# Placement of the slot-matrix transposes in the first visits of the mixture-of-experts loop

A Trainium2 kernel in Tile, reviewed for correctness before it was run.

## The reference

~~~python
import jax, jax.numpy as jnp
from jax import lax
import numpy as np
D_MODEL = 1024
BATCH = 1
SEQ = 256
DEPTH = 1
GRID_W = 64
CTX_LEN = 256
N_HEADS_M = 4
HEAD_DIM_M = 128
W_M = N_HEADS_M * HEAD_DIM_M
N_HEADS_H = 4
HEAD_DIM_H = 128
W_H = N_HEADS_H * HEAD_DIM_H
CONV_K = 3
CHUNK_M = 64
CHUNK_H = 32
N_EXPERTS = 32
TOP_K = 4
D_EXPERT = D_MODEL
SWIGLU_LIMIT = 7.0
SWIGLU_ALPHA = 1.702
MOE_BLOCK = 256
EPS = 1e-6
SPLIT_SIZES = (2 * W_M, W_M, W_M, W_H, W_H, W_H, 2 * W_H, D_MODEL, D_MODEL, 4 * N_HEADS_M)
SPLIT_POINTS = tuple(np.cumsum(SPLIT_SIZES)[:-1].tolist())
N_IN = int(sum(SPLIT_SIZES))
kernel_name = 'hybrid_mlstm_hgrn2_moe_dit'
def rmsnorm(x, w):
    xf = x.astype(jnp.float32)
    y = xf * lax.rsqrt(jnp.mean(xf * xf, axis=-1, keepdims=True) + EPS)
    return (y * w.astype(jnp.float32)).astype(x.dtype)
def head_norm(o, w, dtype):
    B, H, T, d = o.shape
    y = o * lax.rsqrt(jnp.mean(o * o, axis=-1, keepdims=True) + EPS) * w.astype(jnp.float32).reshape(H, 1, d)
    return y.transpose(0, 2, 1, 3).reshape(B, T, H * d).astype(dtype)
def ada_mod(cvec, w, b):
    return jnp.split(jax.nn.silu(cvec) @ w + b, 6, axis=-1)
def modulate(x, shift, scale):
    return x * (1 + scale[:, None, :]) + shift[:, None, :]
def split_heads(a, H):
    B, T, W = a.shape
    return a.reshape(B, T, H, W // H).transpose(0, 2, 1, 3)
def short_conv(a, w, rows, cols):
    B, T, C = a.shape
    y = lax.conv_general_dilated(a.reshape(B, rows, cols, C), w[:, :, None, :].astype(a.dtype), (1, 1), 'SAME',
                                 dimension_numbers=('NHWC', 'HWIO', 'NHWC'), feature_group_count=C)
    return y.reshape(B, T, C)
def to_chunks(a, L):
    B, H, T = a.shape[:3]
    return jnp.moveaxis(a.reshape(B, H, T // L, L, *a.shape[3:]), 2, 0)
def from_chunks(a):
    NC, B, H, L = a.shape[:4]
    return jnp.moveaxis(a, 0, 2).reshape(B, H, NC * L, *a.shape[4:])
def mlstm_scan(q, k, v, ig, lf, state0, with_output):
    L = CHUNK_M
    mask = jnp.tril(jnp.ones((L, L), bool))
    xs = tuple(to_chunks(a, L) for a in (q, k, v, ig, lf))
    def step(carry, inp):
        C, n, m = carry
        qc, kc, vc, ic, fc = inp
        b = jnp.cumsum(fc, axis=-1)
        bL = b[..., -1]
        logw = bL[..., None] - b + ic
        m_new = jnp.maximum(bL + m, jnp.max(logw, axis=-1))
        w = jnp.exp(logw - m_new[..., None])
        decay = jnp.exp(bL + m - m_new)
        C_new = decay[..., None, None] * C + jnp.einsum('bhs,bhsv,bhsd->bhvd', w, vc, kc)
        n_new = decay[..., None] * n + jnp.einsum('bhs,bhsd->bhd', w, kc)
        if not with_output:
            return (C_new, n_new, m_new), None
        logD = jnp.where(mask, b[..., :, None] - b[..., None, :] + ic[..., None, :], -jnp.inf)
        m_inter = b + m[..., None]
        m_t = jnp.maximum(jnp.max(logD, axis=-1), m_inter)
        s = jnp.einsum('bhtd,bhsd->bhts', qc, kc) * jnp.exp(logD - m_t[..., None])
        inter = jnp.exp(m_inter - m_t)
        num = jnp.einsum('bhts,bhsv->bhtv', s, vc) + inter[..., None] * jnp.einsum('bhtd,bhvd->bhtv', qc, C)
        den = jnp.sum(s, axis=-1) + inter * jnp.einsum('bhtd,bhd->bht', qc, n)
        h = num / jnp.maximum(jnp.abs(den), jnp.exp(-m_t))[..., None]
        return (C_new, n_new, m_new), h
    state, h = lax.scan(step, state0, xs)
    return (from_chunks(h) if with_output else None), state
def hgrn_scan(q, k, i, lf, S0, with_output):
    L = CHUNK_H
    mask = jnp.tril(jnp.ones((L, L), bool))
    xs = tuple(to_chunks(a, L) for a in (q, k, i, lf))
    def step(S, inp):
        qc, kc, ic, fc = inp
        A = jnp.cumsum(fc, axis=2)
        AL = A[:, :, -1]
        S_new = jnp.exp(AL)[..., None] * S + jnp.einsum('bhsd,bhsv->bhdv', kc * jnp.exp(AL[:, :, None] - A), ic)
        if not with_output:
            return S_new, None
        diff = jnp.where(mask[:, :, None], A[:, :, :, None, :] - A[:, :, None, :, :], -jnp.inf)
        s = jnp.einsum('bhtsd,bhsd->bhts', qc[:, :, :, None, :] * jnp.exp(diff), kc)
        o = jnp.einsum('bhts,bhsv->bhtv', s, ic) + jnp.einsum('bhtd,bhdv->bhtv', qc * jnp.exp(A), S)
        return S_new, o
    S, o = lax.scan(step, S0, xs)
    return (from_chunks(o) if with_output else None), S
def flip_t(a, d):
    return jnp.flip(a, axis=2) if d else a
def bidir(scan_fn, lat_dirs, ctx_dirs, state0, ctx_out):
    outs_l, outs_c = [], []
    for d in range(2):
        hc, st = scan_fn(*[flip_t(a, d) for a in ctx_dirs[d]], state0, ctx_out)
        hl, _ = scan_fn(*[flip_t(a, d) for a in lat_dirs[d]], st, True)
        outs_l.append(flip_t(hl, d))
        if ctx_out:
            outs_c.append(flip_t(hc, d))
    return outs_l[0] + outs_l[1], (outs_c[0] + outs_c[1] if ctx_out else None)
def mixer_features(h, w_in, b_in, conv_w, lb, rows, cols):
    B, T, _ = h.shape
    f32 = jnp.float32
    p = h @ w_in + b_in
    mqk, mv, mo, hq, hi, hg, hf, ga, gb, mg = jnp.split(p, SPLIT_POINTS, axis=-1)
    mq, mk = jnp.split(jax.nn.silu(short_conv(mqk, conv_w, rows, cols)), 2, axis=-1)
    mq = split_heads(mq, N_HEADS_M).astype(f32) * HEAD_DIM_M ** -0.5
    mk = split_heads(mk, N_HEADS_M).astype(f32)
    mv = split_heads(mv, N_HEADS_M).astype(f32)
    mg = mg.astype(f32).reshape(B, T, 4, N_HEADS_M).transpose(2, 0, 3, 1)
    m_dirs = [(mq, mk, mv, mg[d], jax.nn.log_sigmoid(mg[2 + d])) for d in range(2)]
    hq = split_heads(jax.nn.silu(hq), N_HEADS_H).astype(f32)
    hi = split_heads(hi, N_HEADS_H).astype(f32)
    z = hf.astype(f32).reshape(B, T, 2, W_H)
    h_dirs = []
    for d in range(2):
        lb_d, zd = lb[d], z[:, :, d]
        logf = jnp.logaddexp(jnp.log(lb_d), jnp.log1p(-lb_d) + jax.nn.log_sigmoid(zd))
        kk = (1 - lb_d) * jax.nn.sigmoid(-zd)
        h_dirs.append((hq, split_heads(kk, N_HEADS_H), hi, split_heads(logf, N_HEADS_H)))
    return m_dirs, h_dirs, (mo, hg, ga, gb)
def merge_branches(mo_h, hg_h, gates, m_norm, h_norm, w_pa, w_pb, w_out, dtype):
    mo, hg, ga, gb = gates
    a = head_norm(mo_h, m_norm, dtype) * jax.nn.sigmoid(mo)
    b = head_norm(hg_h, h_norm, dtype) * jax.nn.silu(hg)
    y = jax.nn.sigmoid(ga) * (a @ w_pa) + jax.nn.sigmoid(gb) * (b @ w_pb)
    return y @ w_out
def token_mixer(hl, hc, w_in, b_in, conv_w, lb, m_norm, h_norm, w_pa, w_pb, w_out, ctx_out):
    B, S, _ = hl.shape
    rows = S // GRID_W
    lm, lh, lg = mixer_features(hl, w_in, b_in, conv_w, lb, rows, GRID_W)
    cm, ch, cg = mixer_features(hc, w_in, b_in, conv_w, lb, 1, hc.shape[1])
    f32 = jnp.float32
    m_state0 = (jnp.zeros((B, N_HEADS_M, HEAD_DIM_M, HEAD_DIM_M), f32),
                jnp.zeros((B, N_HEADS_M, HEAD_DIM_M), f32), jnp.zeros((B, N_HEADS_M), f32))
    h_state0 = jnp.zeros((B, N_HEADS_H, HEAD_DIM_H, HEAD_DIM_H), f32)
    ml, mc = bidir(mlstm_scan, lm, cm, m_state0, ctx_out)
    gl, gc = bidir(hgrn_scan, lh, ch, h_state0, ctx_out)
    yl = merge_branches(ml, gl, lg, m_norm, h_norm, w_pa, w_pb, w_out, hl.dtype)
    yc = merge_branches(mc, gc, cg, m_norm, h_norm, w_pa, w_pb, w_out, hc.dtype) if ctx_out else None
    return yl, yc
def moe_ffn(h, w_router, b_router, w_gu, b_gu, w_dn, b_dn):
    B, T, D = h.shape
    f32 = jnp.float32
    xf = h.reshape(B * T, D)
    N = B * T
    logits = xf.astype(f32) @ w_router.astype(f32) + b_router.astype(f32)
    top_v, top_e = lax.top_k(logits, TOP_K)
    wts = jax.nn.softmax(top_v, axis=-1)
    e_flat = top_e.reshape(-1)
    tok_flat = jnp.repeat(jnp.arange(N, dtype=jnp.int32), TOP_K)
    order = jnp.argsort(e_flat)
    se, stok, sw = e_flat[order], tok_flat[order], wts.reshape(-1)[order]
    counts = jnp.bincount(e_flat, length=N_EXPERTS)
    pcounts = (counts + MOE_BLOCK - 1) // MOE_BLOCK * MOE_BLOCK
    start = jnp.cumsum(counts) - counts
    pend = jnp.cumsum(pcounts)
    pstart = pend - pcounts
    dest = pstart[se] + jnp.arange(N * TOP_K) - start[se]
    P = -(-N * TOP_K // MOE_BLOCK) * MOE_BLOCK + N_EXPERTS * MOE_BLOCK
    n_blocks = P // MOE_BLOCK
    ptok = jnp.full((P,), N, jnp.int32).at[dest].set(stok)
    pw = jnp.zeros((P,), f32).at[dest].set(sw)
    block_e = jnp.minimum(jnp.searchsorted(pend, jnp.arange(n_blocks) * MOE_BLOCK, side='right'), N_EXPERTS - 1)
    xb = jnp.concatenate([xf, jnp.zeros((1, D), xf.dtype)])[ptok].reshape(n_blocks, MOE_BLOCK, D)
    def expert_block(args):
        xblk, e = args
        gate, up = jnp.split(xblk @ w_gu[e] + b_gu[e], 2, axis=-1)
        gate = jnp.minimum(gate, SWIGLU_LIMIT)
        up = jnp.clip(up, -SWIGLU_LIMIT, SWIGLU_LIMIT)
        act = (up + 1) * gate * jax.nn.sigmoid(SWIGLU_ALPHA * gate)
        return act @ w_dn[e] + b_dn[e]
    yb = lax.map(expert_block, (xb, block_e)).reshape(P, D)
    y = jax.ops.segment_sum(yb * pw[:, None].astype(yb.dtype), ptok, num_segments=N + 1)[:N]
    return y.reshape(B, T, D)
def setup_inputs(seed: int = 0) -> dict:
    key = jax.random.key(seed)
    ks = jax.random.split(key, 32)
    nrm = jax.random.normal
    D, F, E, H = D_MODEL, D_EXPERT, N_EXPERTS, N_HEADS_M
    i_bias = 0.1 * nrm(ks[10], (DEPTH, 2, H))
    f_bias = 3.0 + 3.0 * jax.random.uniform(ks[11], (DEPTH, 2, H))
    b_in = jnp.concatenate([0.02 * nrm(ks[12], (DEPTH, N_IN - 4 * H)),
                            jnp.concatenate([i_bias, f_bias], axis=1).reshape(DEPTH, 4 * H)], axis=-1)
    return {
        'x': nrm(ks[0], (BATCH, SEQ, D)),
        'c': nrm(ks[1], (BATCH, D)),
        'ctx': nrm(ks[2], (BATCH, CTX_LEN, D)),
        'c_ctx': nrm(ks[3], (D,)),
        'w_ada': 0.5 * D ** -0.5 * nrm(ks[4], (DEPTH, D, 6 * D)),
        'b_ada': 0.02 * nrm(ks[5], (DEPTH, 6 * D)),
        'norm_mix_pre': 1.0 + 0.05 * nrm(ks[6], (DEPTH, D)),
        'norm_mix_post': 1.0 + 0.05 * nrm(ks[7], (DEPTH, D)),
        'norm_ffn_pre': 1.0 + 0.05 * nrm(ks[8], (DEPTH, D)),
        'norm_ffn_post': 1.0 + 0.05 * nrm(ks[9], (DEPTH, D)),
        'w_in': D ** -0.5 * nrm(ks[13], (DEPTH, D, N_IN)),
        'b_in': b_in,
        'conv_w': (CONV_K * CONV_K) ** -0.5 * nrm(ks[14], (DEPTH, CONV_K, CONV_K, 2 * W_M)),
        'lb_raw': 0.1 * nrm(ks[15], (DEPTH + 1, 2, W_H)),
        'm_norm': 1.0 + 0.05 * nrm(ks[16], (DEPTH, W_M)),
        'h_norm': 1.0 + 0.05 * nrm(ks[17], (DEPTH, W_H)),
        'w_pa': W_M ** -0.5 * nrm(ks[18], (DEPTH, W_M, D)),
        'w_pb': W_H ** -0.5 * nrm(ks[19], (DEPTH, W_H, D)),
        'w_out': D ** -0.5 * nrm(ks[20], (DEPTH, D, D)),
        'w_router': D ** -0.5 * nrm(ks[21], (DEPTH, D, E)),
        'b_router': 0.01 * nrm(ks[22], (DEPTH, E)),
        'w_gu': D ** -0.5 * nrm(ks[23], (DEPTH, E, D, 2 * F)),
        'b_gu': 0.02 * nrm(ks[24], (DEPTH, E, 2 * F)),
        'w_dn': F ** -0.5 * nrm(ks[25], (DEPTH, E, F, D)),
        'b_dn': 0.02 * nrm(ks[26], (DEPTH, E, D)),
    }
def reference(x, c, ctx, c_ctx, w_ada, b_ada, norm_mix_pre, norm_mix_post, norm_ffn_pre, norm_ffn_post,
              w_in, b_in, conv_w, lb_raw, m_norm, h_norm, w_pa, w_pb, w_out,
              w_router, b_router, w_gu, b_gu, w_dn, b_dn):
    lb_all = jnp.cumsum(jax.nn.softmax(lb_raw.astype(jnp.float32), axis=0), axis=0)
    for l in range(DEPTH):
        last = l == DEPTH - 1
        sh1, sc1, g1, sh2, sc2, g2 = ada_mod(c, w_ada[l], b_ada[l])
        csh1, csc1, cg1, csh2, csc2, cg2 = ada_mod(c_ctx[None, :], w_ada[l], b_ada[l])
        hl = modulate(rmsnorm(x, norm_mix_pre[l]), sh1, sc1)
        hc = modulate(rmsnorm(ctx, norm_mix_pre[l]), csh1, csc1)
        yl, yc = token_mixer(hl, hc, w_in[l], b_in[l], conv_w[l], lb_all[l], m_norm[l], h_norm[l],
                             w_pa[l], w_pb[l], w_out[l], not last)
        x = x + g1[:, None, :] * rmsnorm(yl, norm_mix_post[l])
        hl = modulate(rmsnorm(x, norm_ffn_pre[l]), sh2, sc2)
        x = x + g2[:, None, :] * rmsnorm(moe_ffn(hl, w_router[l], b_router[l], w_gu[l], b_gu[l], w_dn[l], b_dn[l]),
                                         norm_ffn_post[l])
        if not last:
            ctx = ctx + cg1[:, None, :] * rmsnorm(yc, norm_mix_post[l])
            hc = modulate(rmsnorm(ctx, norm_ffn_pre[l]), csh2, csc2)
            ctx = ctx + cg2[:, None, :] * rmsnorm(
                moe_ffn(hc, w_router[l], b_router[l], w_gu[l], b_gu[l], w_dn[l], b_dn[l]), norm_ffn_post[l])
    return x
_drawn_inputs = setup_inputs
def setup_inputs(seed=0):
    import zlib
    import numpy as np
    out = dict(_drawn_inputs(seed))
    spreads = {}
    factors = {'norm_ffn_post': 3.786, 'lb_raw': 8.0, 'b_router': 4.083, 'b_gu': 8.0, 'b_dn': 8.0}
    for name, (base, spread) in spreads.items():
        noise = np.random.default_rng([zlib.crc32(name.encode()), seed]).standard_normal(out[name].shape)
        drawn = base * np.exp(spread * noise) if base else spread * noise
        out[name] = __import__('jax').numpy.asarray(drawn.astype(out[name].dtype))
    for name, factor in factors.items():
        out[name] = (out[name] * factor).astype(out[name].dtype)
    return out
~~~

## The kernel before

This version passed the check below.

Parts that the change does not touch are left out, as marked.

~~~python
from contextlib import ExitStack
import concourse.bass as bass
import concourse.tile as tile
from concourse import mybir
from concourse._compat import with_exitstack
F32 = mybir.dt.float32
F32R = mybir.dt.float32r
BF = mybir.dt.bfloat16
I32 = mybir.dt.int32
U32 = mybir.dt.uint32
AF = mybir.ActivationFunctionType
OP = mybir.AluOpType
AX = mybir.AxisListType
PSUM = bass.MemoryType.PSUM
P = 128
D = 1024
KB = 8
T = 256
NTOK = 512
HM = 4
E = 32
CAP = 64
EPS = 1e-6
BIG = 30000.0
NEG = -1e30
LEVELS = (64, 32, 16, 8, 4, 2, 1)
NTERM = 11
MQ, MK, MV, MO = 0, 512, 1024, 1536
HQ, HI, HG, HF = 2048, 2560, 3072, 3584
GA, GB, MG = 4608, 5632, 6656
C_ID, C_TRI, C_IOT, C_ROW, C_CM = 0, 128, 256, 320, 352
C_LM = C_CM + 256
NCONST = C_LM + NTERM * 32
# ... lines 34 to 54 left out
def layer_kernel(ctx: ExitStack, tc, x, ctxt, w_ada, b_ada, n_mix_post, n_ffn_post, w_in, b_in, w_pa, w_pb, w_out,
# ... lines 56 to 64 left out
    def pool(name, space=None, stack=ctx):
        kw = {} if space is None else {"space": space}
        return stack.enter_context(tc.tile_pool(name=name, bufs=1, reuse_waits="tile", **kw))
# ... lines 68 to 71 left out
    ident = cp.tile([P, P], F32, name="ident")
    tri = cp.tile([P, P], BF, name="tri")
    onb = cp.tile([P, P], BF, name="onb")
    idb = cp.tile([P, P], BF, name="idb")
    iot = cp.tile([P, CAP], F32, name="iot")
    ecol = cp.tile([P, E], F32, name="ecol")
    wr_sb = cp.tile([P, KB, E], F32, name="wr_sb")
    s2c = cp.tile([P, KB], F32, name="s2c")
    a2c = cp.tile([P, KB], F32, name="a2c")
    br_sb = cp.tile([P, E], F32, name="br_sb")
    eps = cp.tile([P, 1], F32, name="eps")
    bgu = cp.tile([P, 512], F32, name="bgu")
    yss = cp.tile([P, 16], F32, name="yss")
    nwt = [cp.tile([P, w], F32, name=f"nwt{i}") for i, w in enumerate((1,) * 12 + (16,) * 2 + (2,) * 4)]
    one1 = cp.tile([P, 1], F32, name="one1")
# ... lines 87 to 89 left out
    B_ADA, N_PRE, B_IN, N_FFN = 0, 48, 56, 108
    CONV, LB, MN, HN, COND = 0, 72, 88, 92, 96
    g2n = keep.tile([P, D], F32, name="g2n")
    xr = keep.tile([P, 4 * D], F32, name="xr")
    x1, h2 = (xr[:, i * 2 * D:(i + 1) * 2 * D].rearrange("p (c d) -> p c d", c=2) for i in range(2))
    hmh = keep.tile([P, 4 * 512], F32, name="hmh")
# ... lines 96 to 99 left out
    psm = pst.enter_context(tc.tile_pool(name="psm", bufs=1, space=PSUM, side="right", reuse_waits="tile"))
# ... lines 101 to 103 left out
    ada_sb = ctx.enter_context(tc.tile_pool(name="fa", bufs=1, side="right", reuse_waits="tile")).tile(
        [P, 2, 512], F32, name="ada_sb")
    rpool = lambda name, stack: stack.enter_context(tc.tile_pool(name=name, bufs=1, side="right", reuse_waits="tile"))
    fxh = rpool("fxh", ctx)
    fx, ringr, ring0, ring1, fs = (rpool(n, front) for n in ("fx", "ringr", "ring0", "ring1", "fs"))
    cols = fs.tile([P, 116], F32, name="cols")
    cols2 = fs.tile([P, 112], F32, name="cols2")
    xl = fx.tile([P, KB, NTOK], F32R, name="xl")
    xh = fxh.tile([P, KB, NTOK], F32R, name="xh", tag="c8")
    fps = ExitStack()
    fp = pool("fp", stack=fps)
    qT = fp.tile([P, HM, T], F32, name="qT")
    kT = fp.tile([P, HM, NTOK], F32, name="kT")
    img = [fp.tile([P, 6, 66], F32, name=f"img{i}") for i in range(2)]
    img += [a.rearrange("p (r w) -> p r w", w=66) for a in (g2n[:, 0:396], xr[:, 14 * T:14 * T + 396])]
    cim = [fp.tile([P, 258], F32, name="cim"), g2n[:, 400:658]]
    msk = fp.tile([P, NCONST - C_CM], F32, name="msk")
    cmask = msk[:, 0:256].rearrange("p (d t) -> p d t", d=2)
    lmask = msk[:, 256:].rearrange("p (n t) -> p n t", t=32)
    mgb = fp.tile([P, 2], F32, name="mgb")
    wmg = fp.tile([P, KB, 16], F32, name="wmg")
    bvi = fp.tile([P, 2, 512], F32, name="bvi")
    shc = fp.tile([P, 2, KB], F32, name="shc")
    scc = fp.tile([P, 2, KB], F32, name="scc")
    lb = fp.tile([P, 8], F32, name="lb")
    olb = fp.tile([P, 8], F32, name="olb")
    nb = fp.tile([P, 8], F32, name="nb")
    ss = fp.tile([P, 4], F32, name="ss")
    cs = fp.tile([P, KB, 32], F32, name="cs")
    csig = fp.tile([P, 16], F32, name="csig")
    msum = fp.tile([P, 4, 2], F32, name="msum")
    def raw_tile():
        return ringr.tile([P, 2048], F32, name="w", tag="w", bufs=2)
    hg1 = ExitStack()
    hg2 = ExitStack()
    hqT = hg2.enter_context(tc.tile_pool(name="hqs", bufs=1, side="right", reuse_waits="tile")).tile([P, HM, T], F32, name="hqT")
    st = ExitStack()
    sp = pool("sp", stack=st)
    rows = sp.tile([P, 3 * P + 2], F32, name="rows")
# ... lines 143 to 145 left out
    def ada_cols(i):
        t = sp.tile([P, KB, 512], F32, name="aw", tag="aw", bufs=2)
# ... lines 148 to 170 left out
    def mm_bank():
        banks.append("mm" if len(banks) % 3 < 2 or ada_runs else "am")
        return pmm.tile([P, 512], F32, name="mm", tag=banks[-1], bufs=2 if banks[-1] == "mm" else 1)
# ... lines 174 to 182 left out
    def split_tiles():
        n_split[0] += 1
        return [(ring0, ring1)[n_split[0] % 2].tile([P, 2048], F32R, name="wp", tag=t) for t in ("wh", "wl")]
# ... lines 186 to 197 left out
    def columns():
        tcol = psm.tile([P, 2, 116], F32, name="tcol", tag="tr", bufs=1)
# ... lines 200 to 249 left out
    def tokens_T(toks, chunks=(0, 1)):
        for i in chunks:
            for g in range(2):
                tp = psm.tile([P, 4, P], F32, name="tp", tag="A", bufs=2)
# ... lines 254 to 277 left out
    NF = 3
    fw = []
    def load_w(i):
        hl_ = split_tiles() if i < 2 else [sp.tile([P, 2048], F32R, name=n) for n in ("w2h", "w2l")]
        fw.append([a.rearrange("p (k f) -> p k f", k=KB) for a in [win((HQ, HQ + 256, MQ)[i])(None if i < 2 else sp.tile([P, 2048], F32, name="w2"))] + hl_])
# ... lines 283 to 286 left out
    def ada_a(i):
        bank = psm.tile([P, 512], F32, name="ada", tag="O", bufs=1)
# ... lines 289 to 293 left out
    def ada_b(i, between=lambda: None):
        mt = psm.tile([P, 4, P], F32, name="mt", tag="tr", bufs=1)
# ... lines 296 to 319 left out
    w3p = sp.tile([P, 2, 2048], F32R, name="w3p", tag="aw", bufs=2)
# ... lines 321 to 407 left out
    def silu_hq():
        for j in range(2):
            q2 = hqT[:, 2 * j:2 * j + 2]
            sg = hq_.tile([P, 2, T], F32, name="sg", tag="sg", bufs=1)
# ... lines 412 to 440 left out
    def hgrn_head(h):
        q = hqT[:, h]
        rl = (h, 4 + h)
        A = hq_.tile([P, 2, T], F32, name="A", tag="A_", bufs=1)
        nc.vector.tensor_tensor_scan(A[:, 0], scm[0], lf[rl[0]][:, 0:T], 0.0, OP.mult, OP.add)
        nc.vector.tensor_tensor_scan(A[:, 1, ::-1], scm[1][:, ::-1], lf[rl[1]][:, 0:T][:, ::-1], 0.0, OP.mult, OP.add)
        G = hq_.tile([P, 2, T], F32, name="G", tag="G_", bufs=1)
# ... lines 448 to 455 left out
        X = xr[:, 0:14 * T].rearrange("p (d l t) -> p d l t", d=2, t=T)
        Y = hq_.tile([P, 2, 4, P], F32, name="Y", tag="Y", bufs=1)
        q2 = q.rearrange("p (c t) -> p c t", c=2)
        ks = hq_.tile([P, T], F32, name="ks", tag="ks", bufs=1)
# ... lines 460 to 492 left out
        tr = psm.tile([P, 2, 2, P], F32, name="trh", tag="tr", bufs=1)
# ... lines 494 to 496 left out
        kt = hq_.tile([P, 2, 2, P], F32, name="kt", tag="kt", bufs=1)
# ... lines 498 to 500 left out
        so = psm.tile([P, 2, P], F32, name="so", tag="O", bufs=1)
# ... lines 502 to 504 left out
        s0 = hq_.tile([P, 2, P], F32, name="s0", tag="s0", bufs=1)
# ... lines 506 to 519 left out
        pt = hq_.tile([P, 4, P], F32, name="pt", tag="pt", bufs=1)
        nc.scalar.activation(pt, pts, AF.Identity)
        for ch in range(2):
            db = psm.tile([P, NTERM, 32], F32, name="db", tag="A", bufs=2)
# ... lines 524 to 531 left out
            dm = hq_.tile([P, NTERM, 32], F32, name="dm", tag="dm", bufs=1)
            nc.vector.tensor_mul(dm, db, lmask)
            ds_ = hq_.tile([P, 32], F32, name="ds_", tag="ds_", bufs=2)
# ... lines 535 to 539 left out
        for ch in range(2):
            o = psm.tile([P, P], F32, name="ho_", tag="O", bufs=1)
# ... lines 542 to 575 left out
    M = {}
    def mlstm_pool():
# ... lines 578 to 581 left out
        for n in ("gi", "gf", "ga", "gb"):
            M[n] = mp.tile([R36, NTOK], F32, name=n + "_", tag=n + "_")
        M["gcol"] = mp.tile([P, 8, R36], F32, name="gcol")
    def gates():
# ... lines 586 to 589 left out
        wz = mp.tile([P, KB, P], F32R, name="wz", tag="wt0")
        wzl = mp.tile([P, KB, P], F32R, name="wzl", tag="wt1")
# ... lines 592 to 624 left out
        tg = psm.tile([P, 8, R36], F32, name="tg", tag="tr", bufs=1)
# ... lines 626 to 630 left out
    def silu_qk():
        while convs:
            convs.pop(0)()
        sg = hq_.tile([P, 2, NTOK], F32, name="csg", tag="Y")
# ... lines 635 to 657 left out
    def mlstm_head(h):
        mp = M["mp"]
        sA = psm.tile([P, 2, T], F32, name="sA", tag="A", bufs=2)
        sB = psm.tile([P, 2, T], F32, name="sB", tag="tr", bufs=1)
# ... lines 662 to 666 left out
        nx = mp.tile([P, 2, 3, P], F32, name="nx", tag="nx", bufs=1)
# ... lines 668 to 672 left out
        W = []
        for d in range(2):
            wt = mp.tile([P, 7, P], F32, name="wt", tag=f"wt{d}", bufs=1)
# ... lines 676 to 691 left out
        for tch in range(2):
            o = psm.tile([P, 2, P + 1], F32, name="mo_", tag="O", bufs=1)
# ... lines 694 to 702 left out
            den = mp.tile([P, 2], F32, name="den", tag="den", bufs=2)
            dn2 = mp.tile([P, 2], F32, name="dn2", tag="dn2", bufs=2)
# ... lines 705 to 714 left out
    L = {}
    def late_pool():
        hg2.close()
        L["stack"] = ExitStack()
        lp = L["pool"] = L["stack"].enter_context(tc.tile_pool(name="late", bufs=1, side="right", reuse_waits="tile"))
        M["nm"] = rpool("nmp", M["stack"]).tile([P, 2, HM, T], F32, name="nm")
        L["aT"] = lp.tile([P, 2, 2, HM, T], F32R, name="aT")
        L["moh"] = lp.tile([P, 2, HM, T], F32, name="gmoh")
        L["mo"], L["hg"] = L["moh"][:, 0], L["moh"][:, 1]
        L["ga"], L["gb"] = (xr[:, i * 2 * D:(i + 1) * 2 * D].rearrange("p (k t) -> p k t", t=T) for i in range(2))
        L["g1n"] = lp.tile([P, D], F32, name="g1n")
        L["hj"] = ada_sb[:, 0]
    def ada_rest():
# ... lines 728 to 730 left out
        for hf in range(2):
            b = pmm.tile([P, 512], F32, name="am", tag="am", bufs=1)
# ... lines 733 to 740 left out
    def router_columns():
        t = psm.tile([P, 4, P], F32, name="s2t", tag="tr", bufs=1)
# ... lines 743 to 748 left out
        b = psm.tile([P, E], F32, name="sbp", tag="tr", bufs=1)
# ... lines 750 to 753 left out
    def ada_rows():
# ... lines 755 to 758 left out
        for i, dst, vec in ((0, L["g1n"], n_mix_post[0]), (3, g2n, n_ffn_post[0])):
            nc.sync.dma_start(dst, bass.AP(tensor=dr.tensor, offset=dr.offset + 1024 * i, ap=[[0, P], [1, D]]))
            nrm = M["mp"].tile([P, D], F32, name="nrm", tag="wt1")
# ... lines 762 to 805 left out
    def head_norms():
# ... lines 807 to 825 left out
        for i, (src, gate, nrm) in enumerate(((h_m, gmo, MN), (h_h, ghg, HN))):
            for h in range(HM):
                tr = psm.tile([P, 2, P], F32, name="tra", tag="A", bufs=2)
# ... lines 829 to 848 left out
    def small_loads():
# ... lines 850 to 853 left out
        tmp = hq_.tile([P, 352], F32, name="tmp", tag="Y")
# ... lines 855 to 875 left out
    v_sb = pool("vp", stack=vps).tile([P, 4, HM, P + 1], F32, name="v_sb")
    hp = pool("hp", stack=hg1)
    lfs = [hp.tile([P, 4, NTOK], F32, name=f"lf{i}") for i in range(2)]
    kks = hp.tile([P, 4, NTOK], F32, name="kks")
    lf = [lfs[(r % 4) // 2][:, 2 * (r // 4) + r % 2] for r in range(8)]
    kk = [kks[:, 2 * (r // 4) + r % 2] for r in range(8)]
    hq_ = hg2.enter_context(tc.tile_pool(name="hq_", bufs=1, side="right", reuse_waits="tile"))
    nc.gpsimd.memset(v_sb[:, :, :, P:P + 1], 1.0)
    hi_sb = hq_.tile([P, 4, 512], F32, name="hi_sb")
    scm = [hq_.tile([P, T], F32, name=f"scm{d}") for d in range(2)]
    cons1 = hq_.tile([P, T], F32, name="cons1")
# ... lines 887 to 891 left out
    pts = px.tile([P, 4, P], F32, name="pts", tag="xp")
# ... lines 893 to 895 left out
    NR = 9
    order = [0, 1, 2, 8, 6, 5, 4, 7, 3]
    n_chunk = [0]
    NE = 4
    turn = [(e + E // 2) % E for e in range(E)]
    HV = 12
    HD = 3
    EH = turn[HV]
    def chunk(dtype=F32):
        n_chunk[0] += 1
        i = order[(n_chunk[0] - 1) % len(order)]
        return (wr1 if i < 3 else wr2 if i < 8 else fxh).tile([P, 4096], dtype, name="wc", tag=f"c{i}")
# ... lines 908 to 943 left out
    for i, u in enumerate(units[1:], 1):
# ... lines 945 to 948 left out
        for j, blk in enumerate(u[1](*cur)):
# ... lines 950 to 956 left out
            for f, *args in load_at.get((i, j), ()):
                if not gu_first:
# ... lines 959 to 964 left out
                    hn_ = rl.tile([P, 2 * D], F32, name="hn")
# ... lines 966 to 1102 left out
    lg = rl.tile([P, 2, E], F32, name="lg")
    top = rl.tile([P, 2, 8], F32, name="top")
    idx = rl.tile([P, 2, 8], U32, name="idx")
    idf = rl.tile([P, 2, 8], F32, name="idf")
    mbf = rl.tile([P, 2, E], BF, name="mbf")
    R = rl.tile([P, 2, E], F32, name="R")
    cnt = rl.tile([P, E], I32, name="cnt")
    cmax = rl.tile([P, 1], I32, name="cmax")
    eq = hmh[:, 1792:2048].rearrange("p (c j e) -> p c j e", c=2, j=4)
    oh0, oh1 = (hmh[:, c:c + CAP].bitcast(BF).rearrange("p (c s) -> p c s", c=2) for c in (1024, 1088))
    oh0f, oh1f, oh2f = (ada_sb[:, 0, i * P:(i + 1) * P].rearrange("p (c s) -> p c s", c=2) for i in range(3))
    hb = [hb0, hb1, hb2]
    big = hmh[:, 1152:1216].rearrange("p (c e) -> p c e", c=2)
    lgs = [None, None]
    def turned(ch, g):
        tr = psm.tile([P, 4, P], F32, name="trr", tag="A", bufs=2)
# ... lines 1119 to 1121 left out
    def logits(ch):
        lT = psm.tile([P, P], F32, name="lT", tag="O", bufs=1)
# ... lines 1124 to 1128 left out
    def logits_back(ch, lT):
        l_sb = trT[:, ch * P:(ch + 1) * P]
        nc.scalar.copy(l_sb, lT)
        lgs[ch] = psm.tile([P, 4, E], F32, name="lgs", tag="tr", bufs=1)
# ... lines 1133 to 1144 left out
    def bias(u, e, n=CAP, sel=None, gs=None, bank=None):
        G = P // n
        W = D // G
        p_, t = (((pb, "pg"), (pb, "pu")) if n == CAP else ((pb, "dn"), (pm, "sc")))[u]
        if bank is None:
            bank = p_.tile([P, 512], F32, name=t, tag=t, bufs=1 + (t == "sc"))[:, 0:W]
# ... lines 1151 to 1214 left out
    rk = psm.tile([P, 3, E], F32, name="rk", tag="O", bufs=1)
    xp = px.tile([P, KB, CAP], F32, name="xp", tag="xp")
# ... lines 1217 to 1236 left out
    for i in range(3, 8):
        wr2.tile([P, 4096], F32, name="wc", tag=f"c{i}")
    rt = mo = rpool("rt", moe)
    scr_ = rt.tile([P, 2048], F32, name="scr")
    scr = [scr_[:, i * 512:i * 512 + 512] for i in range(4)]
    tw = rt.tile([P, 2, 4], F32, name="tw")
    tsm = rt.tile([P, 2], F32, name="tsm")
    shape = [P, 2, 4, E]
    wsel = rl.tile([P, 2, E], F32, name="wsel")
# ... lines 1246 to 1248 left out
    emi = rl.tile([P, E], I32, name="emi")
    Rv = rl.tile([P, 2, E + 1], F32, name="Rv")
    wv = rl.tile([P, 2, E + 1], F32, name="wv")
    pk = rl.tile([P, P], F32, name="pk")
# ... lines 1253 to 1299 left out
    exchanged(wv, wsel)
    for oh, ohf in ((oh0, oh0f), (oh1, oh1f)):
        nc.vector.tensor_copy(oh, ohf)
    show("R", R.rearrange("p a b -> p (a b)"))
    show("wsel", wsel.rearrange("p a b -> p (a b)"))
    pst.close()
    pm = moe.enter_context(tc.tile_pool(name="pm", bufs=1, space=PSUM, side="right", reuse_waits="tile"))
    acc = h2
    hm4 = [hmh[:, i * 512:(i + 1) * 512] for i in range(4)]
    wT4 = wT.rearrange("p (c j e) -> p c j e", c=2, j=4)
    def weights_T():
        wtp = pm.tile([P, T], F32, name="wtp", tag="sc", bufs=2)
        for ch in range(2):
            nc.tensor.transpose(wtp[:, ch * P:(ch + 1) * P], wT4[:, ch].rearrange("p j e -> p (j e)"), ident)
        nc.vector.tensor_copy(wT, wtp)
    def bias_mm(q_, bank):
        b = bank.rearrange("p (c f) -> p c f", c=2)
        ps_ = slice(32 * q_, 32 * q_ + 32)
        for ch in range(2):
            nc.tensor.matmul(b[:, ch], wT[ps_, ch * P:(ch + 1) * P], bdn[ps_], start=True, stop=True)
        return b
    def sum_bias(q_, b):
        dst = acc[:, :, 256 * q_:256 * q_ + 256]
        nc.vector.tensor_add(dst, dst, b)
    def load_gus(e, last=False):
        gu = []
        while len(gu) < 4:
            t, part_ = load_gu(e, len(gu), False)
            if last:
                part_(0)
                part_(1)
            else:
                part_(0, 2)
            gu.append(t)
        return gu
    def load_dns(e, last=False):
        return [load_dn(e, i, 1 if last and i else 4) for i in range(2)]
    def selection(col, n=CAP, R=Rv):
        oh = mo.tile([P, 2, n], BF, name="oh", tag="oh", bufs=2)
        for ch in range(2):
            nc.vector.tensor_scalar(oh[:, ch], iot[:, 0:n], R[:, ch, col:col + 1], None, op0=OP.is_equal)
        return oh
    def gather(oh, n=CAP, at=0):
        xp = px.tile([P, KB, n], F32, name="xp", tag="xp")
        for k in range(KB):
            i = 0
            for ch in range(2):
                for part in hb:
                    nc.tensor.matmul(xp[:, k], part[:, ch, k * P:(k + 1) * P], oh[:, ch], start=(i == 0), stop=(i == 5))
                    i += 1
        if n < CAP:
            xg = scr[3][:, 0:KB * n].rearrange("p (k c) -> p k c", k=KB)
        else:
            xg = hm4[at % 2].rearrange("p (k c) -> p k c", k=KB)
        modulated(xg, xp)
        return xg
    def slots(oh, n=CAP):
        op_ = pm.tile([P, T], BF, name="op_", tag="ot")
        for ch in range(2):
            for g in range(P // n):
                nc.tensor.transpose(op_[n * g:n * g + n, ch * P:(ch + 1) * P], oh[:, ch], idb)
        ohT = mo.tile([P, T], F32R, name="ohT", tag=f"ohT{n}", bufs=2 if n == CAP else 1)
        nc.vector.tensor_copy(ohT, op_)
        return ohT
    def products(banks, gu, xg, ks, n=CAP):
        G = P // n
        W = D // G
        for k in ks:
            rows_ = gu[k // 2][k % 2] if type(gu[k // 2]) is list else gu[k // 2][:, k % 2]
            for u in range(2):
                for g in range(G):
                    c0 = D * u + W * g
                    nc.tensor.matmul(banks[u][n * g:n * g + n, :], xg[:, k], rows_[:, c0:c0 + W],
                                     start=False, stop=(k == KB - 1), skip_group_check=True)
    def gated(banks, n=CAP, last=False):
        W = D * n // P
        g, u, s = [a[:, 0:W] for a in scr[0:3]]
        cut = (lambda a, i: a.rearrange("p (q j) -> p q j", j=4)[:, :, 2 * i:2 * i + 2]) if last else lambda a, i: a
        for i in range(1 + last):
            g_, s_ = cut(g, i), cut(s, i)
            nc.vector.tensor_scalar(g_, cut(banks[0], i), 7.0, None, op0=OP.min)
            nc.scalar.activation(s_, g_, AF.Sigmoid, scale=1.702)
        for i in range(1 + last):
            g_, u_, s_ = cut(g, i), cut(u, i), cut(s, i)
            nc.vector.tensor_scalar(u_, cut(banks[1], i), 7.0, -7.0, op0=OP.min, op1=OP.max)
            nc.vector.scalar_tensor_tensor(u_, u_, 1.0, g_, op0=OP.add, op1=OP.mult)
            nc.vector.tensor_mul(u_, u_, s_)
        return u
    def act_steps(u, n=CAP, parts=2):
        G = P // n
        J = KB // G
        aT_ = hm4[2][:, 0:J * P].rearrange("p (j g c) -> p j g c", j=J, g=G)
        tp = pm.tile([P, J, G, n], F32, name="tpa", tag="tpa")
        for i in range(parts):
            js = range(i * J // parts, (i + 1) * J // parts)
            for j in js:
                u_ = u[:, j::4] if n == CAP else u[:, j * P:(j + 1) * P]
                nc.tensor.transpose(tp[:, j].rearrange("p g c -> p (g c)"), u_, ident)
            js = slice(js[0], js[-1] + 1)
            nc.scalar.activation(aT_[:, js], tp[:, js], AF.Identity)
            yield aT_
    def act_T(u, n=CAP):
        return next(act_steps(u, n, 1))
    ys = [mo.tile([P, 512], F32R, name=f"ys{i}") for i in range(2)]
    def two_parts(b):
        nc.scalar.copy(ys[0], b)
        nc.vector.tensor_sub(ys[1], b, ys[0].bitcast(F32))
    def down(dn, aT_, tag="dn"):
        b = pb.tile([P, 512], F32, name="dnl", tag=tag)
        for g in range(2):
            for j in range(4):
                for hf in range(2):
                    nc.tensor.matmul(b[64 * hf:64 * hf + 64, :], aT_[:, j, g], dn[g][:, j, hf * 512:hf * 512 + 512],
                                     start=(g == 0 and j == 0), stop=(g == 1 and j == 3), skip_group_check=True)
        return b
    def scatter(col, ohT, ch, first=False):
        s = [pm.tile([P, 512], F32, name="sc", tag="sc", bufs=2) for hf in range(2)]
        for i in range(2):
            for hf in range(2):
                ps_ = slice(64 * hf, 64 * hf + 64)
                nc.tensor.matmul(s[hf], ohT[ps_, ch * P:(ch + 1) * P], ys[i][ps_], start=(i == 0), stop=(i == 1))
        for hf in range(2):
            dst = acc[:, ch, hf * 512:hf * 512 + 512]
            if first:
                nc.vector.tensor_scalar(dst, s[hf], wv[:, ch, col:col + 1], None, op0=OP.mult)
            else:
                nc.vector.scalar_tensor_tensor(dst, s[hf], wv[:, ch, col:col + 1], dst, op0=OP.mult, op1=OP.add)
    def more_slots(e, gu, dn, first):
        n = 32
        if first:
            nc.vector.tensor_scalar(R[:, :, e], R[:, :, e], -float(first), None, op0=OP.add)
        oh = selection(e, n, R)
        xg, ohT = gather(oh, n), slots(oh, n)
        banks = biases(e, n, ident)
        products(banks, gu, xg, range(KB), n)
        aT_ = act_T(gated(banks, n), n)
        for hf in range(2):
            b = pb.tile([P, 512], F32, name="dn", tag="dn")
            for j in range(2):
                for g in range(4):
                    i = 2 * g + j
                    nc.tensor.matmul(b[n * g:n * g + n, :], aT_[:, j, g], dn[i // 4][:, i % 4, hf * 512:hf * 512 + 512],
                                     start=(j == 0), stop=(j == 1), skip_group_check=True)
            two_parts(b)
            for ch in range(2):
                s = pm.tile([P, 512], F32, name="sc", tag="sc", bufs=2)
                for i in range(2):
                    nc.tensor.matmul(s, ohT[:, ch * P:(ch + 1) * P], ys[i], start=(i == 0), stop=(i == 1))
                dst = acc[:, ch, hf * 512:hf * 512 + 512]
                nc.vector.scalar_tensor_tensor(dst, s, wsel[:, ch, e:e + 1], dst, op0=OP.mult, op1=OP.add)
    def scatter_last(e, b, ohT, ys):
        estack.append(exp_table([nc.scalar.copy(ys[0], b)]))
        nc.vector.tensor_sub(ys[1], b, ys[0].bitcast(F32))
        for ch in range(2):
            for hf in range(2):
                ps_ = slice(64 * hf, 64 * hf + 64)
                p_, t = ((pm, "sc"), (pm, "sc"), (pb, "pu"), (pb, "dn"))[2 * ch + hf]
                s = p_.tile([P, 512], F32, name="sc", tag=t, bufs=1 + (t == "sc"))
                for i in range(2):
                    nc.tensor.matmul(s, ohT[ps_, ch * P:(ch + 1) * P], ys[i][ps_], start=(i == 0), stop=(i == 1))
                dst = acc[:, ch, hf * 512:hf * 512 + 512]
                nc.vector.scalar_tensor_tensor(dst, s, wv[:, ch, e:e + 1], dst, op0=OP.mult, op1=OP.add)
                nc.scalar.activation(s, dst, AF.Square, accum_out=yss[:, 2 * ch + hf:2 * ch + hf + 1])
                if ch == 0:
                    nc.gpsimd.tensor_tensor(scr[hf], dst, g2n[:, hf * 512:hf * 512 + 512], op=OP.mult)
        for hf in range(2):
            hs_ = slice(512 * hf, 512 * hf + 512)
            nc.vector.scalar_tensor_tensor(scr[2 + hf], acc[:, 1, hs_], 1.0, g2n[:, hs_], op0=OP.mult, op1=OP.mult)
    def count(src, engines=mybir.ALL_ENGINES):
        return nc.values_load(src, engines=engines, min_val=0, max_val=T + CAP)
    gu_first.append([scr_, xr[:, 2 * D:4 * D]])
    first_dn = []
    for what in ("second", "second", 0, "second", "down", "down", 1):
        if what == "second":
            gu_second.append(load_gu(turn[1], len(gu_second)))
        elif what == "down":
            first_dn.append(load_dn(turn[0], len(first_dn)))
        else:
            nc.sync.dma_start(gu_first[3][what], w_gu[turn[0], 514 + what:1024:4, :])
    loaded = [(gu_first, first_dn), (gu_second, load_dns(turn[1]))]
    visits = [(e, e) for e in turn]
    visits.insert(HV + 1, (EH, E))
    NV = len(visits)
    prev = None
    xgs, ohs, ohTs = {0: xg}, {}, {}
    for n, (e, col) in enumerate(visits):
        final = n == NV - 1
        if n >= 2 and col < E:
            number = e if n < HD else nc.values_load(emi[0:1, e:e + 1], engines=[mybir.EngineType.SP], min_val=0, max_val=E - 1)
            loaded.append((load_gus(number, final), load_dns(number, final)))
        elif n >= 2:
            loaded.append(loaded[-1])
        gu, dn = loaded[n]
        if final:
            most = nc.values_load(cmax[0:1, 0:1], min_val=-2 * CAP, max_val=T)
        if n == NE:
            nc.gpsimd.tensor_copy(wT4, wsel.unsqueeze(2).to_broadcast([P, 2, 4, E]))
            for q_ in range(4):
                nc.gpsimd.dma_start(bdn[32 * q_:32 * q_ + 32], b_dn[:, 256 * q_:256 * q_ + 256])
        if n == 1:
            pcol, pdn, pu = prev
            ohTs.update({0: slots(oh0), 1: slots(oh1)})
            banks = biases(e)
            products(banks, gu, xgs[1], range(0, 2))
            aT_ = act_T(pu)
        elif prev:
            pcol, pdn, pu = prev
            banks = [bias(0, e)]
            aT_ = act_T(pu)
            banks.append(bias(1, e))
            if n == NV - 5:
                weights_T()
            if NV - 4 <= n < NV - 2:
                sum_bias(n % 2, bias_mm(n % 2, pm.tile([P, 512], F32, name="b", tag="sc", bufs=2)))
            two_parts(down(pdn, aT_))
            if n == 2:
                parts12(1, 0)
        if n < 2:
            ohs[n + 2] = selection(visits[n + 2][1])
        if n > 1:
            products(banks, gu, xgs[n], range(0, 2))
            scatter(pcol, ohTs[n - 1], 0)
            if n + 2 < NV:
                ohs[n + 2] = selection(visits[n + 2][1])
            if n == 2:
                parts12(1, 1)
            products(banks, gu, xgs[n], range(2, 3))
            scatter(pcol, ohTs[n - 1], 1)
            if n < NV - 1:
                ohTs[n + 1] = slots(ohs[n + 1])
            if n == 2:
                products(banks, gu, xgs[n], range(3, 6))
                xgs[3] = gather(ohs[3], at=3)
                products(banks, gu, xgs[n], range(6, KB))
            else:
                products(banks, gu, xgs[n], range(3, KB))
        else:
            products(banks, gu, xgs[n], range(2 * n, 4))
            if n == 1:
                nc.vector.tensor_copy(oh2f, ohs[2])
            xp = px.tile([P, KB, CAP], F32, name="xp", tag="xp")
            for ch in range(2):
                first_tokens(xp, (oh1f, oh2f)[n], ch)
            xgs[n + 1] = hm4[(n + 1) % 2].rearrange("p (k c) -> p k c", k=KB)
            modulated(xgs[n + 1], xp)
            products(banks, gu, xgs[n], range(4, KB))
        u = gated(banks, last=final)
        if n == 1:
            two_parts(down(pdn, aT_))
            for ch in range(2):
                part0(ch, 0)
                part0(ch, 1)
                parts12(0, ch)
                scatter(pcol, ohTs[0], ch, True)
            ohTs[2] = slots(ohs[2])
        if final:
            spare = [bias_mm(2 + q_, p_.tile([P, 512], F32, name="b", tag=t)) for q_, (p_, t) in enumerate(((px, "xp"), (pb, "dn")))]
            for aT_ in act_steps(u):
                pass
            for q_ in range(2):
                sum_bias(2 + q_, spare[q_])
            y = down(dn, aT_, "pg")
            break
        if 1 < n < NV - 2:
            xgs[n + 2] = gather(ohs[n + 2], at=n + 2)
        prev = (col, dn, u)
    hand.__exit__(None, None, None)
    y_slot = chunk(F32R)
    ys_last = [y_slot[:, i * 512:i * 512 + 512] for i in range(2)]
    order = [order[n % NR] for n in range(6 * E, 6 * E + NR - 3)]
    with tc.If(most > 0):
        for e in turn:
            with tc.If(nc.values_load(cnt[0:1, e:e + 1], min_val=0, max_val=T) > 0):
                gu, dn = [load_gu(e, i) for i in range(4)], [load_dn(e, i, blocks=True) for i in range(2)]
                for i in range((T - CAP) // 32):
                    more_slots(e, gu, dn, 32 if i else 0)
    scatter_last(turn[-1], y, ohTs[NV - 1], ys_last)
    with tc.manual_schedule():
        ends = []
        for ch in range(2):
            r = yss[:, 4 + ch:5 + ch]
            nc.vector.tensor_add(r, yss[:, 2 * ch:2 * ch + 1], yss[:, 2 * ch + 1:2 * ch + 2])
            ends.append(rstd_begin(r, r, D))
        for ch in range(2):
            ends[ch]()
            for hf in range(2):
                hs_ = slice(512 * hf, 512 * hf + 512)
                nc.vector.scalar_tensor_tensor(x1[:, ch, hs_], scr[2 * ch + hf], yss[:, 4 + ch:5 + ch], x1[:, ch, hs_],
                                               op0=OP.mult, op1=OP.add)
                nc.sync.dma_start(out[ch * P:(ch + 1) * P, hs_], x1[:, ch, hs_])
    estack.pop().close()
    moe.close()
_INS = ["x", "ctx", "w_ada", "b_ada", "norm_mix_post", "norm_ffn_post", "w_in", "b_in", "w_pa", "w_pb", "w_out", "w_router",
        "b_router", "w_gu", "b_gu", "w_dn", "b_dn"]
_OUTS = [((1, 256, 1024), "float32")]
def _arrays(inputs):
    import numpy as np
    a = {n: np.ascontiguousarray(inputs[n]) for n in _INS}
    a["consts"] = _constants()
    rows = lambda *ns: np.concatenate([np.asarray(inputs[n]).reshape(-1)[:MG if n == "b_in" else None].reshape(-1, P) for n in ns])
    v = np.zeros((P, 3 * P + 2), np.float32)
    v[:108, 0:P] = rows("b_ada", "norm_mix_pre", "b_in")
    v[108:116, 0:P] = np.asarray(inputs["norm_ffn_pre"]).reshape(2, P, 4).transpose(0, 2, 1).reshape(8, P)
    v[:112, P:2 * P] = rows("conv_w", "lb_raw", "m_norm", "h_norm", "c", "c_ctx")
    v[:, 2 * P:3 * P] = a["consts"][:, C_ID:C_ID + P]
    g = np.asarray(inputs["b_in"]).reshape(-1)[MG:MG + 16]
    for i in range(4):
        v[32 * (i % 2):32 * (i % 2) + 4, 3 * P + i // 2] = g[4 * i:4 * i + 4]
    a["vecs"] = v
    return a
def kernel(**inputs):
    import numpy as _np
    import concourse.bacc as _bacc
    import concourse.tile as _tile
    from concourse import mybir as _mybir
    from concourse.bass_utils import run_bass_kernel_spmd as _run
    nc = _bacc.Bacc("TRN2", target_bir_lowering=False, num_devices=1)
    arrays, args = {}, []
    for name, a in _arrays(inputs).items():
        arrays[f"in_{name}_dram"] = a
        args.append(nc.dram_tensor(f"in_{name}_dram", a.shape, _mybir.dt.from_np(a.dtype), kind="ExternalInput").ap())
    for i, (shape, dtype) in enumerate(_OUTS):
        dt = _mybir.dt.from_np(_np.dtype(dtype))
        args.append(nc.dram_tensor(f"out_{i}_dram", shape, dt, kind="ExternalOutput").ap())
    with _tile.TileContext(nc) as tc:
        layer_kernel(tc, *args)
    r = _run(nc, [arrays], core_ids=[0])
    return r.results[0]["out_0_dram"]
~~~

## The change

The second visit opened by transposing the one-hot slot matrices of visits 0 and 1, although visit 1's transpose is first needed by its scatter in visit 2. The change keeps only visit 0's transpose at the start. It makes visit 1's after the gather for visit 2, just before the last `products` of the visit. The biases and first products of the second expert can then start earlier on TensorE, and VectorE has one copy fewer ahead of them.

~~~diff
--- before.py
+++ after.py
@@ -1497,9 +1497,9 @@
             for q_ in range(4):
                 nc.gpsimd.dma_start(bdn[32 * q_:32 * q_ + 32], b_dn[:, 256 * q_:256 * q_ + 256])
         if n == 1:
             pcol, pdn, pu = prev
-            ohTs.update({0: slots(oh0), 1: slots(oh1)})
+            ohTs[0] = slots(oh0)
             banks = biases(e)
             products(banks, gu, xgs[1], range(0, 2))
             aT_ = act_T(pu)
         elif prev:
@@ -1541,8 +1541,10 @@
             for ch in range(2):
                 first_tokens(xp, (oh1f, oh2f)[n], ch)
             xgs[n + 1] = hm4[(n + 1) % 2].rearrange("p (k c) -> p k c", k=KB)
             modulated(xgs[n + 1], xp)
+            if n == 1:
+                ohTs[1] = slots(oh1)
             products(banks, gu, xgs[n], range(4, KB))
         u = gated(banks, last=final)
         if n == 1:
             two_parts(down(pdn, aT_))
~~~

## The check

The check is the build for the chip, then a run in the instruction-level simulator with its race detector on. The run must end, and the outputs must be finite and agree with the reference within bounds. The ways it can end:

A. it passes
B. a data race: two accesses to the same memory (SBUF, PSUM or DRAM) that nothing orders, a PSUM bank conflict among them
C. a semaphore race: a wait that different increments can meet, or an increment or clear that is not ordered with a wait and can change what the wait sees
D. deadlock or hang: instructions wait on each other for ever, whether the build finds the cycle, the simulator stops, or the run times out
E. NaN or inf turns up in an output or on the way
F. wrong values: finite, but they differ from the reference by more than the check allows
G. a read of memory that was never written or still holds another tile's data, or an access out of bounds
H. the build refuses the kernel: no space, an operand or instruction that the hardware rules do not allow, or a check of the builder such as low-precision accumulation
I. the chip stops the program with an error

## The review, before the run

The change moves one call, `slots(oh1)`, from the top of visit 1 to after `modulated(xgs[n + 1], xp)`. The questions are what the call reads, which slots it takes, and what happens to its source in between.

**Slots and order of tiles.**
- `ohT` has tag `ohT64` and two buffers. First writes are still in the order `ohTs[0]`, `ohTs[1]`, `ohTs[2]`, `ohTs[3]`.
- `ohTs[2]` reuses the first buffer after `scatter(pcol, ohTs[0], ch, True)`, which comes before it. `ohTs[3]` reuses the second after the two scatters with `ohTs[1]` in visit 2. Safe.
- `op_` has the one `ot` buffer, freed by the VectorE copy inside `slots`. No later call holds it while waiting for something behind it, so no deadlock over slots.
- PSUM tags in use (`xp`, `pg`, `pu`, `dn`, two `sc`, `ot`, `tpa`) are as before. No new bank sharing.
- `ohTs[1]` is first read in visit 2 by `scatter(pcol, ohTs[n - 1], 0)`, after the new place. Safe.

**The source, `oh1`.** This place deserves the least trust. `oh0` and `oh1` are not tiles of their own. They are bf16 views of `hmh` at `for c in (1024, 1088)`, so `oh1` is fp32 columns 1088 to 1151.

`hm4` cuts the same `hmh` into quarters, and `hm4[2]` is columns 1024 to 1535. `act_steps` puts its result there: `aT_ = hm4[2][:, 0:J * P]`. With `n` = 64, `G` is 2 and `J` is 4, so it fills all 512 columns. `oh1` is exactly the `j = 0, g = 1` block of `aT_`.

Visit 1 now runs as follows:
1. `slots(oh0)` reads columns 1024 to 1087.
2. `aT_ = act_T(pu)` writes columns 1024 to 1535 through `nc.scalar.activation(aT_[:, js], tp[:, js], AF.Identity)`.
3. Products, the gather and `modulated` run; `modulated` writes `hm4[0]`.
4. `slots(oh1)` reads columns 1088 to 1151, which now hold expert activations.

Before the change both reads came ahead of step 2. Nothing rewrites `oh1` afterwards. The fp32 copy `oh1f` in `ada_sb` is still good, but `slots` is given `oh1`.

**What form the failure takes.** The overlap lies inside one tile, so the framework orders the transposes after the ScalarE write. That makes it neither a race nor a read of another tile's bytes, and the bytes have been written. The data are simply the wrong contents.

`aT_` is full fp32. Read as bf16, each word gives a high half (a rough activation) and a low half made of mantissa bits. A low half has an all-ones exponent about once in 256.

The block has 128 × 64 = 8192 words. Even if only some 32 of the 64 slots hold distinct tokens, that is over 4000 distinct low halves, so 16 or more NaN or inf patterns are expected. Other low halves are finite values up to about 1e38, which can overflow in the products or squares.

`tensor_copy(ohT, op_)` carries these to F32R. The scatter matmul contracts over slots, so one NaN spoils a token's whole row. The multiply by `wv` does not remove it, since NaN times zero is NaN. `acc` keeps it, and the final norm and `out` follow.

**Other checks.**
- `down(pdn, aT_)` still reads `aT_` intact, because `slots` does not write `hmh`.
- `first_tokens` in visit 0 uses `oh1f`, which is untouched. `xgs` is correct.
- Shapes, dtypes and operands of the moved call are unchanged, so the build should accept it.
- Semaphores are generated. The moved transposes wait on an ScalarE write that is already earlier in the program, so there is no cycle.

Finite-but-wrong values would need the low mantissa halves of `aT_` to hold no all-ones exponent, but nothing on its path rounds it to F32R.

Chances: A 2, B 2, C 0, D 1, E 86, F 7, G 1, H 1, I 0.

Forecast: E

## The result

The version produced NaN or inf.

~~~text
NonfiniteError: op__4683 has 46 nan elements, 0.140380859375%
~~~

## The repair

A later version passed the same check. Against the failing version:

~~~diff
--- before.py
+++ after.py
@@ -1103,19 +1103,19 @@
     lg = rl.tile([P, 2, E], F32, name="lg")
     top = rl.tile([P, 2, 8], F32, name="top")
     idx = rl.tile([P, 2, 8], U32, name="idx")
     idf = rl.tile([P, 2, 8], F32, name="idf")
     mbf = rl.tile([P, 2, E], BF, name="mbf")
     R = rl.tile([P, 2, E], F32, name="R")
     cnt = rl.tile([P, E], I32, name="cnt")
     cmax = rl.tile([P, 1], I32, name="cmax")
     eq = hmh[:, 1792:2048].rearrange("p (c j e) -> p c j e", c=2, j=4)
-    oh0, oh1 = (hmh[:, c:c + CAP].bitcast(BF).rearrange("p (c s) -> p c s", c=2) for c in (1024, 1088))
+    oh0, oh1 = (a.bitcast(BF).rearrange("p (c s) -> p c s", c=2) for a in (hmh[:, 1024:1088], ada_sb[:, 0, 384:448]))
     oh0f, oh1f, oh2f = (ada_sb[:, 0, i * P:(i + 1) * P].rearrange("p (c s) -> p c s", c=2) for i in range(3))
     hb = [hb0, hb1, hb2]
     big = hmh[:, 1152:1216].rearrange("p (c e) -> p c e", c=2)
     lgs = [None, None]
     def turned(ch, g):
         tr = psm.tile([P, 4, P], F32, name="trr", tag="A", bufs=2)
         for k in range(4):
             nc.tensor.transpose(tr[:, k], block_of(x1[:, ch], 4 * g + k), ident)
         return tr
~~~

## Why

**The fault.** `oh1` is not a tile of its own. In the failing version it is a bf16 view of `hmh`, made by `for c in (1024, 1088)`, so it lies in fp32 columns 1088 to 1151. `hm4` cuts the same tile into quarters, and `hm4[2]` is columns 1024 to 1535.

`act_steps` writes its result there: `aT_ = hm4[2][:, 0:J * P]`. With `n` = 64, `G` is 2 and `J` is 4, so all 512 columns are written. The block `j = 0, g = 1` covers offsets 64 to 127, which is columns 1088 to 1151 and so the whole of `oh1`.

**Order of events.** Visit 0 has no `prev` and makes no `act_T` call. In visit 1 the failing version does this:
1. `ohTs[0] = slots(oh0)` reads columns 1024 to 1087 while they still hold the one-hot matrix.
2. `aT_ = act_T(pu)` overwrites columns 1024 to 1535 with fp32 activations.
3. `ohTs[1] = slots(oh1)` transposes columns 1088 to 1151 as bf16.

Before the change, both `slots` calls preceded step 2. Both uses are in one tile and are ordered in program order. The read is therefore well ordered and of written bytes, but it gets the later contents.

**The message.** Among the lines printed, `op_` is made only in `slots`, as `pm.tile([P, T], BF, name="op_", tag="ot")`, with 128 × 256 = 32768 elements. 46 of 32768 is 0.140380859375 %, the figure printed.

`slots` transposes each half of `oh` into both 64-partition halves of `op_`. If all four transposes had landed when the check fired, that is 23 NaN per copy. The source has 8192 fp32 words. The high bf16 half of each is a truncated activation. The low half is mantissa bits, whose eight exponent positions are all ones about once in 256. That gives about 32 for 8192 words if those bits are evenly spread, with a wider scatter if some slots hold equal values, so 23 fits. The run stopped at `op_`, before the scatter that would use `ohTs[1]`.

**The repair.** Its one line takes `oh1` from `ada_sb[:, 0, 384:448]` instead of `hmh[:, 1088:1152]`. The fp32 one-hot copies `oh0f`, `oh1f` and `oh2f` occupy columns 0 to 383 of the same row. The new place is therefore free of them, and no line printed writes it between the copy `nc.vector.tensor_copy(oh, ohf)` and the late transpose. `act_T` no longer touches the source of `slots(oh1)`.

This cures the fault rather than hiding it: the late transpose reads the one-hot matrix again, and the later version passed the whole check, values included. `oh0` keeps columns 1024 to 1087, which is safe because `slots(oh0)` still precedes `act_T(pu)`. The rewritten generator form and the unchanged address of `oh0` do nothing for the fault. The new order of the transposes stays.

Restoring the old order would also remove the fault, though the columns would still be shared: the version before the change, which passed, is exactly that.

**Not settled.** The message names `op_` but no trip. That it is the transpose of `oh1` follows from the code and from the repair, which changes nothing else. The even split of the 46 is an inference. Lines left out might also use `ada_sb`; only the passing run speaks for them.

## On a chip

The harm is real on a chip too: the transposes would read activation bits in place of the one-hot matrix, and the scatter of visit 1's expert would mix wrong or NaN weights into `acc`. This rests on the code, where the overwrite precedes the read in program order, and on the Trainium skill's PSUM page, which says that transposes write the input dtype uncast; it was not run on a chip.

## The review in hindsight

The review named the cause and the letter. The deciding step was resolving the views to columns: "`oh1` is exactly the `j = 0, g = 1` block of `aT_`". It then listed the trip in program order and saw that step 2 writes what step 4 reads.

The second useful step was asking what form the failure takes. It separated wrong contents from a race ("the framework orders the transposes after the ScalarE write") and from a read of foreign bytes. It then counted all-ones exponents in the low bf16 halves to choose E over F.

Its floor of "16 or more NaN or inf patterns" agrees with 46 NaN in `op_`, or 23 per copy if the two partition halves are equal. The simulator stopped earlier than the path to `out` that it traced, at `op_` itself, which the same case covers.

## What to carry to other kernels

When a read is moved later, resolve its operand to the underlying tile and column range, then list every write to those columns between the old place and the new one. Views cut by different names from one tile (`oh1`, `hm4[2]`) hide such a reuse. Automatic ordering within a tile does not help, because it keeps program order and program order is what changed. Fp32 data read as bf16 can yield NaN patterns from its low halves, so stale or overwritten contents can show up as a non-finite value rather than as a mismatch.
